# A change to a kernel

A Trainium2 kernel in Tile. Each change is traced through the code before it is run; then its result is given, and at the end why.

## The inputs

From the reference program:

~~~python
D_MODEL = 2048
BATCH = 1
SEQ = 256
DEPTH = 1
HEAD_DIM = 128
MIX_WIDTH = D_MODEL
MOBA_WIDTH = MIX_WIDTH // 2
MOBA_HEADS = MOBA_WIDTH // HEAD_DIM
MOBA_BLOCK = 256
MOBA_TOPK = 3
MOBA_QCHUNK = 32
DIFF_WIDTH = MIX_WIDTH - MOBA_WIDTH
DIFF_V_DIM = 2 * HEAD_DIM
DIFF_HEADS = DIFF_WIDTH // DIFF_V_DIM
DIFF_QK_DIM = HEAD_DIM
DIFF_QK_WIDTH = DIFF_HEADS * 2 * DIFF_QK_DIM
DIFF_QBLOCK = 128
IN_SIZES = (MOBA_WIDTH, MOBA_WIDTH, MOBA_WIDTH, DIFF_QK_WIDTH, DIFF_QK_WIDTH, DIFF_WIDTH)
IN_WIDTH = sum(IN_SIZES)
N_GROUPS = 4
EXPERTS_PER_GROUP = 8
N_EXPERTS = N_GROUPS * EXPERTS_PER_GROUP
EXPERT_TOPK = 2
D_EXPERT = D_MODEL // 4
RMS_EPS = 1e-6
ALIBI_MAX_BIAS = 8.0
kernel_name = "hymba_moba_diffattn_hmoe"
_drawn_inputs = setup_inputs
def setup_inputs(seed: int = 0) -> dict:
    key = jax.random.key(seed)
    ks = jax.random.split(key, 20)
    f32 = jnp.float32
    nrm = lambda k, shape, s: jax.random.normal(k, shape, f32) * s
    L = DEPTH
    return {
        "x": jax.random.normal(ks[0], (BATCH, SEQ, D_MODEL), f32),
        "norm_mix_w": 1.0 + nrm(ks[1], (L, D_MODEL), 0.02),
        "w_in": nrm(ks[2], (L, D_MODEL, IN_WIDTH), D_MODEL ** -0.5),
        "lambda_q1": nrm(ks[3], (L, DIFF_QK_DIM), 0.1),
        "lambda_k1": nrm(ks[4], (L, DIFF_QK_DIM), 0.1),
        "lambda_q2": nrm(ks[5], (L, DIFF_QK_DIM), 0.1),
        "lambda_k2": nrm(ks[6], (L, DIFF_QK_DIM), 0.1),
        "diff_subln_w": 1.0 + nrm(ks[7], (L, DIFF_V_DIM), 0.02),
        "w_out": nrm(ks[8], (L, MIX_WIDTH, D_MODEL), MIX_WIDTH ** -0.5),
        "norm_ffn_w": 1.0 + nrm(ks[9], (L, D_MODEL), 0.02),
        "w_router_group": nrm(ks[10], (L, D_MODEL, N_GROUPS), D_MODEL ** -0.5),
        "b_router_group": nrm(ks[11], (L, N_GROUPS), 0.01),
        "w_router_expert": nrm(ks[12], (L, D_MODEL, N_EXPERTS), D_MODEL ** -0.5),
        "b_router_expert": nrm(ks[13], (L, N_EXPERTS), 0.01),
        "w_gate": nrm(ks[14], (L, N_EXPERTS, D_MODEL, D_EXPERT), D_MODEL ** -0.5),
        "w_up": nrm(ks[15], (L, N_EXPERTS, D_MODEL, D_EXPERT), D_MODEL ** -0.5),
        "w_down": nrm(ks[16], (L, N_EXPERTS, D_EXPERT, D_MODEL), D_EXPERT ** -0.5),
        "norm_final_w": 1.0 + nrm(ks[17], (D_MODEL,), 0.02),
    }
def setup_inputs(seed=0):
    import zlib
    import numpy as np
    out = dict(_drawn_inputs(seed))
    spreads = {}
    factors = {'b_router_group': 8.0,
     'b_router_expert': 11.331,
     'norm_final_w': 22.642,
     'diff_subln_w': 3.133,
     'norm_ffn_w': 3.766}
    for name, (base, spread) in spreads.items():
        noise = np.random.default_rng([zlib.crc32(name.encode()), seed]).standard_normal(out[name].shape)
        drawn = base * np.exp(spread * noise) if base else spread * noise
        out[name] = __import__('jax').numpy.asarray(drawn.astype(out[name].dtype))
    for name, factor in factors.items():
        out[name] = (out[name] * factor).astype(out[name].dtype)
    return out
~~~

## The kernel

This version passes the check below. Parts that the changes do not touch are left out, as marked.

~~~python
from contextlib import ExitStack
import concourse.bass as bass
import concourse.tile as tile
from concourse import mybir
from concourse.bass import ds
from concourse.masks import make_identity
from concourse._compat import with_exitstack
F32 = mybir.dt.float32
F32R = mybir.dt.float32r
BF16 = mybir.dt.bfloat16
I32 = mybir.dt.int32
AF = mybir.ActivationFunctionType
ALU = mybir.AluOpType
AX = mybir.AxisListType
PSUM = bass.MemoryType.PSUM
P = 128
T = 256
NTT = T // P
D = 2048
NK = D // P
W_IN = 6144
CH = 512
NDC = D // CH
EPS = 1e-6
LAMBDA_INIT = 0.8 - 0.6
QSCALE = P ** -0.5
MASK = -1e30
NE = 32
NGRP = 4
EPG = 8
F = 512
NF = F // P
C = 32
EB = 4
NITEM = 16
N_RING = 12
QA, KA, VA, QB, KB, VB = (i * 1024 for i in range(6))
def row_broadcast(src, offset, n):
    return bass.AP(tensor=src.tensor, offset=src.offset + offset, ap=[[0, P], [1, n]])
@with_exitstack
def hybrid_trunk_kernel(ctx: ExitStack, tc: tile.TileContext, x, norm_mix_w, w_in, lambda_q1, lambda_k1,
                        lambda_q2, lambda_k2, diff_subln_w, w_out, norm_ffn_w, w_router_group,
                        b_router_group, w_router_expert, b_router_expert, w_gate, w_up, w_down,
                        norm_final_w, out):
    nc = tc.nc
    x, out, w_in, w_out = x[0], out[0], w_in[0], w_out[0]
    w_gate, w_up, w_down = w_gate[0], w_up[0], w_down[0]
    const = ctx.enter_context(tc.tile_pool(name="const", bufs=1))
    big = ctx.enter_context(tc.tile_pool(name="big", bufs=1))
    work = ctx.enter_context(tc.tile_pool(name="work", bufs=2))
    psum = ctx.enter_context(tc.tile_pool(name="psum", bufs=4, space=PSUM))
    uid = [0]
    def nm(s):
        uid[0] += 1
        return f"{s}_{uid[0]}"
    def ps(tag, shape):
        return psum.tile(shape, F32, tag=tag, name=nm("ps" + tag), bufs=4)
    def wt(tag, shape, dtype=F32, bufs=2):
        return work.tile(shape, dtype, tag=tag, name=nm(tag), bufs=bufs)
    def ring(shape, dtype=F32):
        return big.tile(shape, dtype, tag="ring", name=nm("ring"), bufs=N_RING)
    def ct(shape, name, dtype=F32):
        return const.tile(shape, dtype, name=name)
    def rsqrt(dst, v, tag):
        n = list(dst.shape)
        t = wt(tag, n, bufs=1)
        nc.vector.tensor_scalar(dst.bitcast(I32), v.bitcast(I32), -0.5, 1597463007.0, op0=ALU.mult, op1=ALU.add)
        for _ in range(3):
            nc.vector.tensor_mul(t, dst, dst)
            nc.vector.tensor_mul(t, t, v)
            nc.vector.tensor_scalar(t, t, -0.5, 1.5, op0=ALU.mult, op1=ALU.add)
            nc.vector.tensor_mul(dst, dst, t)
    xa = const.tile([P, NTT, D], F32, name="xa")
    x_v = x.rearrange("(a p) d -> p a d", p=P)
    def load_x(c):
        nc.sync.dma_start(xa[:, :, c * CH:(c + 1) * CH], x_v[:, :, c * CH:(c + 1) * CH])
    load_x(0)
    rows = wt("junk", [34, P], bufs=1)
    nc.scalar.dma_start(rows[0:16, :], norm_mix_w[0].rearrange("(k p) -> k p", p=P))
    nc.scalar.dma_start(rows[16:18, :], diff_subln_w[0].rearrange("(k p) -> k p", p=P))
    nc.scalar.dma_start(rows[18:34, :], norm_ffn_w[0].rearrange("(k p) -> k p", p=P))
    ident = ct([P, P], "ident")
    make_identity(nc, ident)
    cols = ct([P, 34], "cols")
    pc = ps("B", [P, 34])
    nc.tensor.transpose(pc, rows, ident[0:34, 0:34])
    nc.vector.tensor_copy(cols, pc)
    nmix, nsub, nffn = cols[:, 0:16], cols[:, 16:18], cols[:, 18:34]
    xh = [ring([P, 8, T], F32R) for _ in range(2)]
    xl = [ring([P, 8, T], F32R) for _ in range(2)]
    ssx = ct([P, NTT, NDC], "ssx")
    def x_chunk(c):
        for kp in range(2 * c, 2 * c + 2):
            pt = ps("B", [P, 2, T])
            for k in range(2):
                kt = 2 * kp + k
                for t in range(NTT):
                    nc.tensor.transpose(pt[:, k, t * P:(t + 1) * P], xa[:, t, kt * P:(kt + 1) * P], ident)
            for k in range(2):
                kt = 2 * kp + k
                h, l = xh[kt // 8][:, kt % 8, :], xl[kt // 8][:, kt % 8, :]
                nc.scalar.activation(h, pt[:, k, :], AF.Copy, scale=nmix[:, kt:kt + 1])
                nc.vector.scalar_tensor_tensor(l, pt[:, k, :], nmix[:, kt:kt + 1], h.bitcast(F32),
                                               op0=ALU.mult, op1=ALU.subtract)
    def x_stats(c):
        for t in range(NTT):
            junk = wt("junk", [P, CH], bufs=1)
            nc.scalar.activation(junk, xa[:, t, c * CH:(c + 1) * CH], AF.Square,
                                 accum_out=ssx[:, t, c:c + 1])
    def load_w(src, k0, c0, nk=4, parts=1):
        piece = ring([P, nk, CH])
        n = nk // parts
        for i in range(parts):
            nc.sync.dma_start(piece[:, i * n:(i + 1) * n, :],
                              src[(k0 + i * n) * P:(k0 + (i + 1) * n) * P, c0:c0 + CH]
                              .rearrange("(k p) c -> p k c", p=P))
        return piece
    def product(pts, lh, ll, piece, first, last):
        for kp in range(2):
            whl = wt("w8", [P, 2, 2, CH], F32R)
            wh, wl = whl[:, 0], whl[:, 1]
            w = piece[:, 2 * kp:2 * kp + 2, :]
            nc.scalar.activation(wh, w, AF.Copy)
            nc.vector.tensor_tensor(wl, w, wh.bitcast(F32), op=ALU.subtract)
            for k in range(2):
                kt = 2 * kp + k
                st, sp = first and kt == 0, last and kt == 3
                for t in range(NTT):
                    nc.tensor.matmul(pts[t], lh(kt, t), wh[:, k, :], start=st, stop=False)
                    nc.tensor.matmul(pts[t], lh(kt, t), wl[:, k, :], start=False, stop=False)
                    nc.tensor.matmul(pts[t], ll(kt, t), wh[:, k, :], start=False, stop=sp)
    def x_lhs(tiles, q):
        return lambda kt, t: tiles[(4 * q + kt) // 8][:, (4 * q + kt) % 8, t * P:(t + 1) * P]
    rstd = ct([P, NTT], "rstd")
    rstdq = ct([P, NTT], "rstdq")
    def make_rstd():
        v = wt("var", [P, NTT], bufs=1)
        nc.vector.tensor_reduce(v, ssx, axis=AX.X, op=ALU.add)
        nc.vector.tensor_scalar(v, v, 1.0 / D, EPS, op0=ALU.mult, op1=ALU.add)
        rsqrt(rstd, v, "rsq_a")
        nc.vector.tensor_scalar(rstdq, rstd, QSCALE, None, op0=ALU.mult)
    def project(col0, dst, scale, first=False):
        pts = [ps("A", [P, CH]) for _ in range(NTT)]
        for q in range(4):
            if first and q > 0:
                load_x(q)
            piece = load_w(w_in, 4 * q, col0, parts=2 if first and q == 0 else 1)
            if first:
                x_chunk(q)
            product(pts, x_lhs(xh, q), x_lhs(xl, q), piece, q == 0, q == 3)
        if first:
            for q in range(4):
                x_stats(q)
            make_rstd()
        for t in range(NTT):
            nc.scalar.activation(dst[:, t, :], pts[t], AF.Copy, scale=scale[:, t:t + 1])
    dist = ct([P, 3 * P], "dist")
    lam = ct([P, 1], "lam")
    def attention_consts():
        nc.gpsimd.iota(dist[:, 0:P], pattern=[[1, P]], base=0, channel_multiplier=-1,
                       allow_small_or_imprecise_dtypes=True)
        nc.gpsimd.iota(dist[:, P:3 * P], pattern=[[1, T]], base=-P, channel_multiplier=-1,
                       allow_small_or_imprecise_dtypes=True)
        nc.gpsimd.affine_select(dist[:, 0:P], dist[:, 0:P], pattern=[[-1, P]], compare_op=ALU.is_ge,
                                fill=MASK, base=0, channel_multiplier=1)
        nc.gpsimd.affine_select(dist[:, P:3 * P], dist[:, P:3 * P], pattern=[[-1, T]], compare_op=ALU.is_ge,
                                fill=MASK, base=P, channel_multiplier=1)
        lv = wt("junk", [P, 4, P], bufs=1)
        for i, v in enumerate((lambda_q1, lambda_q2, lambda_k1, lambda_k2)):
            nc.scalar.dma_start(lv[:, i, :], row_broadcast(v, 0, P))
        nc.vector.tensor_mul(lv[:, 0:2, :], lv[:, 0:2, :], lv[:, 2:4, :])
        ls = wt("lams", [P, 2], bufs=1)
        nc.vector.tensor_reduce(ls, lv[:, 0:2, :], axis=AX.X, op=ALU.add)
        nc.scalar.activation(ls, ls, AF.Exp)
        nc.vector.tensor_sub(lam, ls[:, 0:1], ls[:, 1:2])
        nc.vector.tensor_scalar(lam, lam, LAMBDA_INIT, None, op0=ALU.add)
    QT = (slice(0, P), slice(P, 3 * P))
    def bias_of(slope):
        b = wt("bias", [P, 3 * P])
        nc.gpsimd.tensor_scalar(b, dist, slope, None, op0=ALU.mult)
        return b
    def softmax(qk, c0, bias):
        pt = ps("B", [P, 2, T])
        for i in range(2):
# ... lines 185 to 188 left out
        sc = ps("B", [P, 3 * P])
# ... lines 190 to 192 left out
        mx = wt("smax", [P, NTT], bufs=4)
# ... lines 194 to 203 left out
    def transposed(pr):
        pt = ps("B", [P, 3, P])
        for i in range(3):
            nc.tensor.transpose(pt[:, i, :], pr[:, i * P:(i + 1) * P], ident)
        aT = wt("aT", [P, 3, P])
        nc.scalar.activation(aT, pt, AF.Copy)
        return aT
    def moba_head(qk, v, j, slope, mx, ft):
        pr, rs = softmax(qk, j * P, bias_of(slope))
        for t in range(NTT):
            nc.vector.tensor_scalar(pr[:, QT[t]], pr[:, QT[t]], rs[:, t:t + 1], None, op0=ALU.mult)
        aT = transposed(pr)
        po = ps("B", [P, T])
        nc.tensor.matmul(po, v[:, 0, j * P:(j + 1) * P], aT[:, 0:2, :].rearrange("p a t -> p (a t)"),
                         start=True, stop=False)
        nc.tensor.matmul(po[:, P:T], v[:, 1, j * P:(j + 1) * P], aT[:, 2, :], start=False, stop=True)
        nc.scalar.activation(mx[:, 0, ft, :], po, AF.Copy)
        nc.vector.tensor_tensor(mx[:, 1, ft, :], po, mx[:, 0, ft, :].bitcast(F32), op=ALU.subtract)
    def diff_head(qk, v, j, slope, mx, ft):
        bias = bias_of(slope)
        p1, r1 = softmax(qk, 2 * j * P, bias)
# ... lines 225 to 232 left out
        po = ps("B", [P, NTT, 2 * P])
# ... lines 234 to 247 left out
        pt = ps("B", [P, 2, T])
# ... lines 249 to 256 left out
    def projections(cq, ck, cv, first=False):
        qk = big.tile([P, 2, NTT, CH], F32, tag="qk", name=nm("qk"), bufs=2)
        v = big.tile([P, NTT, CH], F32, tag="v", name=nm("v"), bufs=2)
        project(cq, qk[:, 0], rstdq, first)
        project(ck, qk[:, 1], rstd)
        project(cv, v, rstd)
        return qk, v
    def attention(kind, half, qk, v):
        mx = big.tile([P, 2, 4, T], F32R, tag="mx", name=nm("mx"), bufs=3)
        if kind == "diff":
            for j in range(2):
                diff_head(qk, v, j, 2.0 ** (-2 * (2 * half + j + 1)), mx, 2 * j)
        else:
            for j in range(4):
                moba_head(qk, v, j, 2.0 ** (-(4 * half + j + 1)), mx, j)
        return mx
    def out_product(mx, ft0, done=None):
        for dc in range(NDC):
            pts = [ps("A", [P, CH]) for _ in range(NTT)]
            piece = load_w(w_out, ft0, dc * CH)
            product(pts, lambda kt, t: mx[:, 0, kt, t * P:(t + 1) * P],
                    lambda kt, t: mx[:, 1, kt, t * P:(t + 1) * P], piece, True, True)
            for t in range(NTT):
                xs = xa[:, t, dc * CH:(dc + 1) * CH]
                nc.vector.tensor_add(xs, xs, pts[t])
            if done is not None:
                done(dc)
    wrs = ct([P, NK, 36], "wrs")
    bias36 = ct([P, 36], "bias36")
    nfp = ct([P, NK], "nfp")
    iota1 = ct([P, P], "iota1")
    desc8 = ct([P, NE], "desc8")
    desc4 = ct([P, NGRP], "desc4")
    sel36 = ct([P, 36], "sel36")
    before = ct([P, P], "before", BF16)
    ones = ct([P, P], "ones", BF16)
    upto = ct([NE, NE], "upto")
    def router_consts():
        nc.gpsimd.dma_start(wrs[:, :, 0:4], w_router_group[0].rearrange("(k p) g -> p k g", p=P))
        nc.gpsimd.dma_start(wrs[:, :, 4:36], w_router_expert[0].rearrange("(k p) g -> p k g", p=P))
        nc.vector.tensor_tensor(wrs, wrs, nffn[:, :, None].to_broadcast([P, NK, 36]), op=ALU.mult)
        nc.gpsimd.dma_start(bias36[:, 0:4], row_broadcast(b_router_group, 0, 4))
        nc.gpsimd.dma_start(bias36[:, 4:36], row_broadcast(b_router_expert, 0, NE))
        nc.gpsimd.dma_start(nfp, norm_ffn_w[0].rearrange("(p k) -> p k", k=NK))
        kw = dict(allow_small_or_imprecise_dtypes=True)
        nc.gpsimd.iota(iota1, pattern=[[1, P]], base=1, channel_multiplier=0, **kw)
        nc.gpsimd.iota(desc8, pattern=[[0, NGRP], [-1, EPG]], base=EPG, channel_multiplier=0, **kw)
        nc.gpsimd.iota(desc4, pattern=[[-1, NGRP]], base=NGRP, channel_multiplier=0, **kw)
        nc.vector.tensor_add(sel36, ident[:, 0:36], ident[:, 64:100])
        nc.vector.memset(ones, 1.0)
        nc.gpsimd.affine_select(before, ones, pattern=[[1, P]], compare_op=ALU.is_gt, fill=0.0,
                                base=0, channel_multiplier=-1)
        ones_f = wt("ones_f", [NE, NE], bufs=1)
        nc.vector.memset(ones_f, 1.0)
        nc.gpsimd.affine_select(upto, ones_f, pattern=[[1, NE]], compare_op=ALU.is_ge, fill=0.0,
                                base=0, channel_multiplier=-1)
    ss2 = ct([P, NTT, NDC], "ss2")
    pl = [None]
    def router_chunk(dc):
        if dc == 0:
            pl[0] = ps("B", [P, T])
        for kp in range(2 * dc, 2 * dc + 2):
            pt = ps("B", [P, 2, T])
# ... lines 320 to 333 left out
    rstd2 = ct([P, NTT], "rstd2")
    hp = []
    comb = ct([P, NTT, NGRP, EPG], "comb")
    mask = ct([P, NTT, NGRP, EPG], "mask", BF16)
    posm = ct([P, NTT, NE], "posm")
    def bc(ap, shape):
        while len(ap.shape) < len(shape):
            ap = ap[..., None]
        return ap.to_broadcast(shape)
    def route():
        v = wt("var", [P, NTT], bufs=1)
        nc.vector.tensor_reduce(v, ss2, axis=AX.X, op=ALU.add)
        nc.vector.tensor_scalar(v, v, 1.0 / D, EPS, op0=ALU.mult, op1=ALU.add)
        rsqrt(rstd2, v, "rsq_a")
        lgT = wt("qkT", [P, T])
        nc.vector.memset(lgT, 0.0)
        for k in range(2):
            nc.vector.tensor_copy(lgT[64 * k:64 * k + 36, :], pl[0][64 * k:64 * k + 36, :])
        for t in range(NTT):
            h = big.tile([P, NK, P], F32, tag="mx", name=nm("hp"), bufs=3)
            nc.scalar.activation(h, xa[:, t, :].rearrange("t (p k) -> t k p", k=NK), AF.Copy,
                                 scale=rstd2[:, t:t + 1])
            hp.append(h)
        pg = ps("B", [P, NTT, 36])
        for t in range(NTT):
            nc.tensor.matmul(pg[:, t, :], lgT[:, t * P:(t + 1) * P], sel36, start=True, stop=True)
        lg = wt("lg", [P, NTT, 36], bufs=1)
        for t in range(NTT):
            nc.vector.scalar_tensor_tensor(lg[:, t, :], pg[:, t, :], rstd2[:, t:t + 1], bias36,
                                           op0=ALU.mult, op1=ALU.add)
        S4, S8 = [P, NTT, NGRP], [P, NTT, NGRP, EPG]
        def r4(name):
            return wt("r_" + name, S4, bufs=1)
        def r8(name):
            return wt("r_" + name, S8, bufs=1)
        d8 = desc8[:, None, :].to_broadcast([P, NTT, NE])
        def flat(ap):
            return ap.rearrange("p a g e -> p a (g e)")
        ex = wt("r_ex", [P, NTT, 2, NGRP], bufs=1)
        el = lg[:, :, 4:36].rearrange("p a (g e) -> p a g e", e=EPG)
        m1 = r4("m1")
        nc.vector.tensor_reduce(m1, el, axis=AX.X, op=ALU.max)
        es = r8("es")
        nc.vector.tensor_tensor(es, el, bc(m1, S8), op=ALU.subtract)
        oh1 = r8("oh1")
        nc.vector.scalar_tensor_tensor(flat(oh1), flat(es), 0.0, d8, op0=ALU.is_equal, op1=ALU.mult)
        q1 = r4("q1")
        nc.vector.tensor_reduce(q1, oh1, axis=AX.X, op=ALU.max)
        nc.vector.tensor_tensor(oh1, oh1, bc(q1, S8), op=ALU.is_equal)
        nc.vector.scalar_tensor_tensor(flat(es), flat(oh1), MASK, flat(es), op0=ALU.mult, op1=ALU.add)
        m2 = ex[:, :, 1, :]
        nc.vector.tensor_reduce(m2, es, axis=AX.X, op=ALU.max)
# ... lines 386 to 389 left out
        oh2 = r8("oh2")
        nc.vector.tensor_tensor(oh2, es, bc(m2, S8), op=ALU.is_equal)
        nc.vector.tensor_tensor(flat(oh2), flat(oh2), d8, op=ALU.mult)
        nc.vector.tensor_reduce(q1, oh2, axis=AX.X, op=ALU.max)
        nc.vector.tensor_tensor(oh2, oh2, bc(q1, S8), op=ALU.is_equal)
        ohg = r4("ohg")
        nc.vector.scalar_tensor_tensor(ohg, gs, 0.0, desc4[:, None, :].to_broadcast(S4),
                                       op0=ALU.is_equal, op1=ALU.mult)
        nc.vector.tensor_reduce(gm, ohg, axis=AX.X, op=ALU.max)
        nc.vector.tensor_tensor(ohg, ohg, bc(gm, S4), op=ALU.is_equal)
        both = r8("both")
        nc.vector.tensor_add(both, oh1, oh2)
        nc.vector.tensor_tensor(mask, both, bc(ohg, S8), op=ALU.mult)
        pp = ps("B", [P, NTT, NE])
        m_of = [mask[:, t].rearrange("p g e -> p (g e)") for t in range(NTT)]
        nc.tensor.matmul(pp[:, 0, :], before, m_of[0], start=True, stop=True)
        nc.tensor.matmul(pp[:, 1, :], ones, m_of[0], start=True, stop=False)
        nc.tensor.matmul(pp[:, 1, :], before, m_of[1], start=False, stop=True)
        nc.vector.scalar_tensor_tensor(posm, pp, 1.0, mask.rearrange("p a g e -> p a (g e)"),
                                       op0=ALU.add, op1=ALU.mult)
        nc.scalar.activation(ex, ex, AF.Exp)
        gsum = wt("r_gsum", [P, NTT], bufs=1)
        nc.vector.tensor_reduce(gsum, ex[:, :, 0, :], axis=AX.X, op=ALU.add)
        w1, w2 = r4("w1"), r4("w2")
        nc.vector.tensor_scalar(w1, ex[:, :, 1, :], 1.0, None, op0=ALU.add)
        nc.vector.tensor_tensor(w1, w1, bc(gsum, S4), op=ALU.mult)
        nc.vector.reciprocal(w1, w1)
        nc.vector.tensor_mul(w1, w1, ohg)
        nc.vector.tensor_mul(w2, w1, ex[:, :, 1, :])
        nc.vector.tensor_tensor(comb, oh1, bc(w1, S8), op=ALU.mult)
        nc.vector.tensor_tensor(oh2, oh2, bc(w2, S8), op=ALU.mult)
# ... lines 421 to 424 left out
    def overflow_table():
        pcn = ps("B", [NE, 1])
        for t in range(NTT):
            nc.tensor.matmul(pcn, mask[:, t].rearrange("p g e -> p (g e)"), ones[:, 0:1],
                             start=t == 0, stop=t == NTT - 1)
        n = wt("o_n", [NE, 1], bufs=1)
        nc.vector.tensor_copy(n, pcn)
        ext = wt("o_ext", [NE, 2], bufs=1)
        nc.vector.tensor_scalar(ext[:, 0:1], n, float(C), None, op0=ALU.is_gt)
        nc.vector.tensor_scalar(ext[:, 1:2], n, float(C + P), None, op0=ALU.is_gt)
        nc.vector.tensor_add(n, ext[:, 0:1], ext[:, 1:2])
        rhs = wt("o_rhs", [NE, 2, NE], bufs=1)
        nc.vector.tensor_copy(rhs[:, 0, :], upto)
        nc.vector.tensor_copy(rhs[:, 1, :], ident[0:NE, 0:NE])
        lhs = wt("bias", [NE, P])
        nc.vector.tensor_copy(lhs, n.to_broadcast([NE, P]))
        po = ps("B", [P, 2, NE])
        nc.tensor.matmul(po, lhs, rhs, start=True, stop=True)
        cum = wt("o_cum", [P, 2, NE], bufs=1)
        nc.vector.tensor_copy(cum, po)
        S = [P, NITEM, NE]
        idx = iota1[:, 0:NITEM]
        hit = wt("junk", S, bufs=1)
        nc.vector.tensor_tensor(hit, cum[:, 0:1, :].to_broadcast(S), bc(idx, S), op=ALU.is_lt)
        fe = wt("o_fe", [P, NITEM], bufs=1)
        nc.vector.tensor_reduce(fe, hit, axis=AX.X, op=ALU.add)
        nc.vector.tensor_scalar(fe, fe, float(NE - 1), None, op0=ALU.min)
        nc.vector.tensor_copy(item_e, fe[0:1, :])
        nc.vector.tensor_copy(nitem, cum[0:1, 0, NE - 1:NE])
        nc.vector.tensor_tensor(hit, hit, cum[:, 1:2, :].to_broadcast(S), op=ALU.mult)
        nc.vector.tensor_reduce(fe, hit, axis=AX.X, op=ALU.add)
        nc.vector.tensor_sub(fe, idx, fe)
        nc.vector.tensor_scalar(item_r, fe, -float(P), float(P - C), op0=ALU.mult, op1=ALU.add)
    def gather(sel):
        hT = big.tile([P, NK, P], F32, tag="qk", name=nm("hT"), bufs=2)
        for g in range(4):
            pt = ps("B", [P, 4, P])
            for k in range(4):
                for t in range(NTT):
                    nc.tensor.matmul(pt[:, k, :], hp[t][:, 4 * g + k, :], sel[:, t, :],
                                     start=t == 0, stop=t == NTT - 1)
            nc.vector.tensor_tensor(hT[:, 4 * g:4 * g + 4, :], pt, bc(nfp[:, 4 * g:4 * g + 4], [P, 4, P]),
                                    op=ALU.mult)
        return hT
    def scatter_matrix(sel, weight, wshape):
        sw = wt("prob", [P, NTT, P], bufs=3)
        nc.vector.tensor_tensor(sw.rearrange("p a (j s) -> p a j s", j=wshape[2]),
                                sel.rearrange("p a (j s) -> p a j s", j=wshape[2]), weight, op=ALU.mult)
        pt = ps("B", [P, T])
        for t in range(NTT):
            nc.tensor.transpose(pt[:, t * P:(t + 1) * P], sw[:, t, :], ident)
        swT = wt("aT", [P, T])
        nc.scalar.activation(swT, pt, AF.Copy)
        return swT
    def scatter(swT, y):
        for t in range(NTT):
            for dc in range(NDC):
                po = ps("A", [P, CH])
                nc.tensor.matmul(po, swT[:, t * P:(t + 1) * P], y[:, dc * CH:(dc + 1) * CH],
                                 start=True, stop=True)
                xs = xa[:, t, dc * CH:(dc + 1) * CH]
                nc.vector.tensor_add(xs, xs, po)
    def silu_mul(a, u, shape):
        e = wt("bias", shape)
        nc.scalar.activation(e, a, AF.Exp, scale=-1.0)
        nc.vector.tensor_scalar(e, e, 1.0, None, op0=ALU.add)
        nc.vector.reciprocal(e, e)
        act = wt("ob", shape)
        nc.vector.tensor_tensor(act, e, a, op=ALU.mult)
        nc.vector.tensor_tensor(act, act, u, op=ALU.mult)
        return act
    def gu_view(w, e):
        return w[e].rearrange("(p k) f -> p k f", k=NK)
    def d_view(e):
        return w_down[e].rearrange("(f p) d -> p f d", p=P)
    def load_expert(e):
        g, u = [], []
        for i in range(4):
            for lst, w in ((g, w_gate), (u, w_up)):
                piece = ring([P, 4, F])
                nc.sync.dma_start(piece, gu_view(w, e)[:, 4 * i:4 * i + 4, :])
                lst.append(piece)
        d = []
        for f in range(NF):
            piece = ring([P, D])
            nc.sync.dma_start(piece, d_view(e)[:, f, :])
            d.append(piece)
        return g, u, d
    def expert(hT, j, weights, y):
        g, u, d = weights
        H = F // 2
        pgu = ps("B", [P, H])
        for k in range(NK):
            for i, w in enumerate((g, u)):
                for h in range(2):
                    q = 32 * (2 * i + h)
                    nc.tensor.matmul(pgu[q:q + C, :], hT[:, k, j * C:(j + 1) * C],
                                     w[k // 4][:, k % 4, h * H:(h + 1) * H], start=k == 0, stop=k == NK - 1)
        gu = wt("qkT", [P, H])
        nc.scalar.activation(gu, pgu, AF.Copy)
        pt = ps("B", [P, 2, 4, C])
        for c in range(2):
            nc.tensor.transpose(pt[:, c], gu[:, c * P:(c + 1) * P], ident)
        act = silu_mul(pt[:, :, 0:2, :], pt[:, :, 2:4, :], [P, 2, 2, C])
        py = ps("B", [P, CH])
        for f in range(NF):
            for dc in range(NDC):
                nc.tensor.matmul(py[32 * dc:32 * dc + C, :], act[:, f % 2, f // 2, :],
                                 d[f][:, dc * CH:(dc + 1) * CH], start=f == 0, stop=f == NF - 1)
        for dc in range(NDC):
            dst = y[j * C:(j + 1) * C, dc * CH:(dc + 1) * CH]
            if dc % 2:
                nc.vector.tensor_copy(dst, py[32 * dc:32 * dc + C, :])
            else:
                nc.scalar.activation(dst, py[32 * dc:32 * dc + C, :], AF.Copy)
    def select(first_e):
        sel = wt("prob", [P, NTT, P], bufs=3)
        shape = [P, NTT, EB, C]
        nc.vector.tensor_tensor(sel.rearrange("p a (j s) -> p a j s", j=EB),
                                iota1[:, None, None, 0:C].to_broadcast(shape),
                                bc(posm[:, :, first_e:first_e + EB], shape), op=ALU.is_equal)
        return sel
    comb_f = comb.rearrange("p a g e -> p a (g e)")
    def expert_group(first_e, weights):
        shape = [P, NTT, EB, C]
        sel = select(first_e)
        hT = gather(sel)
        swT = scatter_matrix(sel, bc(comb_f[:, :, first_e:first_e + EB], shape), shape)
        y = wt("w8", [P, D])
        for j in range(EB):
            expert(hT, j, weights(first_e + j), y)
        scatter(swT, y)
    def overflow_item(i):
        e = nc.values_load(item_e[0:1, ds(i, 1)], min_val=0, max_val=NE - 1)
        pos = wt("o_pos", [P, NTT, 1], bufs=1)
        cw = wt("o_cw", [P, NTT, 1], bufs=1)
        sh = wt("o_sh", [P, 1], bufs=1)
        nc.vector.tensor_copy(pos, posm[:, :, ds(e, 1)])
        nc.vector.tensor_copy(cw, comb_f[:, :, ds(e, 1)])
        nc.vector.tensor_copy(sh, item_r[:, ds(i, 1)])
        nc.vector.tensor_scalar(pos, pos, sh, None, op0=ALU.add)
        sel = wt("prob", [P, NTT, P], bufs=3)
        shape = [P, NTT, 1, P]
        nc.vector.tensor_tensor(sel, iota1[:, None, :].to_broadcast([P, NTT, P]),
                                pos.to_broadcast([P, NTT, P]), op=ALU.is_equal)
        hT = gather(sel)
        swT = scatter_matrix(sel, bc(cw, shape), shape)
        pa, pu = ps("A", [P, F]), ps("A", [P, F])
        for q in range(4):
            for pt, w in ((pa, w_gate), (pu, w_up)):
                piece = ring([P, 4, F])
                nc.sync.dma_start(piece, w[ds(e, 1)].rearrange("o (p k) f -> p (o k) f", k=NK)[:, 4 * q:4 * q + 4, :])
                for k in range(4):
                    kt = 4 * q + k
                    nc.tensor.matmul(pt, hT[:, kt, :], piece[:, k, :], start=kt == 0, stop=kt == NK - 1)
        acts = []
        for pt in (pa, pu):
            s = big.tile([P, F], F32, tag="v", name=nm("s"), bufs=2)
            nc.scalar.activation(s, pt, AF.Copy)
            acts.append(s)
        pts = [ps("A", [P, NF, P]) for _ in range(2)]
        for s, pt in zip(acts, pts):
            for f in range(NF):
                nc.tensor.transpose(pt[:, f, :], s[:, f * P:(f + 1) * P], ident)
        sg = acts[0].rearrange("p (f s) -> p f s", f=NF)
        act = acts[1].rearrange("p (f s) -> p f s", f=NF)
        nc.scalar.activation(sg, pts[0], AF.Exp, scale=-1.0)
        nc.vector.tensor_scalar(sg, sg, 1.0, None, op0=ALU.add)
        nc.vector.reciprocal(sg, sg)
        nc.vector.tensor_tensor(act, sg, pts[0], op=ALU.mult)
        nc.vector.tensor_tensor(act, act, pts[1], op=ALU.mult)
        py = [ps("A", [P, CH]) for _ in range(NDC)]
        for f in range(NF):
            piece = ring([P, D])
            nc.sync.dma_start(piece, w_down[ds(e, 1)].rearrange("o (f p) d -> p (o f) d", p=P)[:, f, :])
            for dc in range(NDC):
                nc.tensor.matmul(py[dc], act[:, f, :], piece[:, dc * CH:(dc + 1) * CH],
                                 start=f == 0, stop=f == NF - 1)
        y = wt("w8", [P, D])
        for dc in range(NDC):
            nc.scalar.activation(y[:, dc * CH:(dc + 1) * CH], py[dc], AF.Copy)
        scatter(swT, y)
    ssf = ct([P, NTT, NDC], "ssf")
    def final_norm(wfin):
        for t in range(NTT):
            for dc in range(NDC):
                junk = wt("junk", [P, CH], bufs=1)
                nc.scalar.activation(junk, xa[:, t, dc * CH:(dc + 1) * CH], AF.Square,
                                     accum_out=ssf[:, t, dc:dc + 1])
            v = wt("varf", [P, 1])
            nc.vector.tensor_reduce(v, ssf[:, t, :], axis=AX.X, op=ALU.add)
            nc.vector.tensor_scalar(v, v, 1.0 / D, EPS, op0=ALU.mult, op1=ALU.add)
            r = wt("rstdf", [P, 1])
            rsqrt(r, v, "rsq_f")
            for dc in range(NDC):
                s = slice(dc * CH, (dc + 1) * CH)
                nc.vector.scalar_tensor_tensor(xa[:, t, s], xa[:, t, s], r, wfin[:, s],
                                               op0=ALU.mult, op1=ALU.mult)
                nc.sync.dma_start(out[t * P:(t + 1) * P, s], xa[:, t, s])
    qkv = projections(QB, KB, VB, first=True)
    attention_consts()
    router_consts()
    mx0 = attention("diff", 0, *qkv)
    qkv = projections(QB + CH, KB + CH, VB + CH)
    mx1 = attention("diff", 1, *qkv)
    out_product(mx0, 8)
    qkv = projections(QA, KA, VA)
    mx2 = attention("moba", 0, *qkv)
    out_product(mx1, 12)
    qkv = projections(QA + CH, KA + CH, VA + CH)
    mx3 = attention("moba", 1, *qkv)
    out_product(mx2, 0)
    out_product(mx3, 4, router_chunk)
    route()
    overflow_table()
    for e in range(0, NE - EB, EB):
        expert_group(e, load_expert)
    wfin = big.tile([P, D], F32, tag="mx", name="wfin", bufs=3)
    nc.gpsimd.dma_start(wfin, row_broadcast(norm_final_w, 0, D))
    expert_group(NE - EB, load_expert)
    n = nc.values_load(nitem, min_val=0, max_val=NITEM)
    with tc.For_i(0, n, 1) as i:
        overflow_item(i)
    final_norm(wfin)
_INS = ['x', 'norm_mix_w', 'w_in', 'lambda_q1', 'lambda_k1', 'lambda_q2', 'lambda_k2', 'diff_subln_w', 'w_out',
        'norm_ffn_w', 'w_router_group', 'b_router_group', 'w_router_expert', 'b_router_expert', 'w_gate', 'w_up',
        'w_down', 'norm_final_w']
_OUTS = [((1, 256, 2048), 'float32')]
def kernel(**inputs):
    import numpy as _np
    import concourse.bacc as _bacc
    import concourse.tile as _tile
    from concourse import mybir as _mybir
# ... lines 658 to 660 left out
    for name in _INS:
        a = _np.ascontiguousarray(inputs[name])
        arrays[f"in_{name}_dram"] = a
        args.append(nc.dram_tensor(f"in_{name}_dram", a.shape, _mybir.dt.from_np(a.dtype), kind="ExternalInput").ap())
    for i, (shape, dtype) in enumerate(_OUTS):
        dt = _mybir.dt.from_np(_np.dtype(dtype))
        args.append(nc.dram_tensor(f"out_{i}_dram", shape, dt, kind="ExternalOutput").ap())
    with _tile.TileContext(nc) as tc:
        hybrid_trunk_kernel(tc, *args)
    r = _run(nc, [arrays], core_ids=[0])
    got = tuple(r.results[0][f"out_{i}_dram"] for i in range(len(_OUTS)))
    return got[0]
~~~

## The check

Each version is built for the chip and then run in the instruction-level simulator with its race detector on. The run must end, and the outputs must be finite and agree with the reference within bounds. A version can fail by a data race, a semaphore race, a deadlock, NaN or inf, wrong values, a read of memory that it has not written, or a refusal by the build. The simulator fills memory that was never written with NaN and refuses most reads of bytes that still belong to an earlier tile. Tile gives a tile its slot at its first write; tiles of one tag take their slots in the order in which the code first writes them, while other ready work may be reordered; a deadlock over slots is found when the kernel is built.

## Change 1, to the kernel above

~~~diff
--- before.py
+++ after.py
@@ -33,7 +33,7 @@
 C = 32
 EB = 4
 NITEM = 16
-N_RING = 12
+N_RING = 13
 QA, KA, VA, QB, KB, VB = (i * 1024 for i in range(6))
 def row_broadcast(src, offset, n):
     return bass.AP(tensor=src.tensor, offset=src.offset + offset, ap=[[0, P], [1, n]])
@@ -70,22 +70,31 @@
             nc.vector.tensor_mul(t, t, v)
             nc.vector.tensor_scalar(t, t, -0.5, 1.5, op0=ALU.mult, op1=ALU.add)
             nc.vector.tensor_mul(dst, dst, t)
+    def load(dst, src):
+        tc.keep_in_program_order(nc.sync.dma_start(dst, src))
     xa = const.tile([P, NTT, D], F32, name="xa")
     x_v = x.rearrange("(a p) d -> p a d", p=P)
     def load_x(c):
-        nc.sync.dma_start(xa[:, :, c * CH:(c + 1) * CH], x_v[:, :, c * CH:(c + 1) * CH])
+        load(xa[:, :, c * CH:(c + 1) * CH], x_v[:, :, c * CH:(c + 1) * CH])
     load_x(0)
-    rows = wt("junk", [34, P], bufs=1)
-    nc.scalar.dma_start(rows[0:16, :], norm_mix_w[0].rearrange("(k p) -> k p", p=P))
-    nc.scalar.dma_start(rows[16:18, :], diff_subln_w[0].rearrange("(k p) -> k p", p=P))
-    nc.scalar.dma_start(rows[18:34, :], norm_ffn_w[0].rearrange("(k p) -> k p", p=P))
     ident = ct([P, P], "ident")
     make_identity(nc, ident)
-    cols = ct([P, 34], "cols")
-    pc = ps("B", [P, 34])
-    nc.tensor.transpose(pc, rows, ident[0:34, 0:34])
-    nc.vector.tensor_copy(cols, pc)
-    nmix, nsub, nffn = cols[:, 0:16], cols[:, 16:18], cols[:, 18:34]
+    ones_r = ct([P, P], "ones_r")
+    nc.vector.memset(ones_r, 1.0)
+    cols = ct([P, 2, 22], "cols")
+    def columns(i, vectors):
+        n = sum(v.shape[1] for v in vectors) // P
+        rows = wt("junk", [n, P], bufs=1)
+        r = 0
+        for v in vectors:
+            k = v.shape[1] // P
+            nc.scalar.dma_start(rows[r:r + k, :], v[0].rearrange("(k p) -> k p", p=P))
+            r += k
+        pc = ps("B", [P, n])
+        nc.tensor.transpose(pc, rows, ident[0:n, 0:n])
+        nc.vector.tensor_copy(cols[:, i, 0:n], pc)
+    columns(0, [norm_mix_w])
+    nmix, nffn, nsub = cols[:, 0, 0:16], cols[:, 1, 0:16], cols[:, 1, 16:18]
     xh = [ring([P, 8, T], F32R) for _ in range(2)]
     xl = [ring([P, 8, T], F32R) for _ in range(2)]
     ssx = ct([P, NTT, NDC], "ssx")
@@ -105,15 +114,15 @@
     def x_stats(c):
         for t in range(NTT):
             junk = wt("junk", [P, CH], bufs=1)
-            nc.scalar.activation(junk, xa[:, t, c * CH:(c + 1) * CH], AF.Square,
-                                 accum_out=ssx[:, t, c:c + 1])
+            tc.keep_in_program_order(
+                nc.scalar.activation(junk, xa[:, t, c * CH:(c + 1) * CH], AF.Square,
+                                     accum_out=ssx[:, t, c:c + 1]))
     def load_w(src, k0, c0, nk=4, parts=1):
         piece = ring([P, nk, CH])
         n = nk // parts
         for i in range(parts):
-            nc.sync.dma_start(piece[:, i * n:(i + 1) * n, :],
-                              src[(k0 + i * n) * P:(k0 + (i + 1) * n) * P, c0:c0 + CH]
-                              .rearrange("(k p) c -> p k c", p=P))
+            load(piece[:, i * n:(i + 1) * n, :],
+                 src[(k0 + i * n) * P:(k0 + (i + 1) * n) * P, c0:c0 + CH].rearrange("(k p) c -> p k c", p=P))
         return piece
     def product(pts, lh, ll, piece, first, last):
         for kp in range(2):
@@ -165,13 +174,13 @@
                                 fill=MASK, base=0, channel_multiplier=1)
         nc.gpsimd.affine_select(dist[:, P:3 * P], dist[:, P:3 * P], pattern=[[-1, T]], compare_op=ALU.is_ge,
                                 fill=MASK, base=P, channel_multiplier=1)
-        lv = wt("junk", [P, 4, P], bufs=1)
-        for i, v in enumerate((lambda_q1, lambda_q2, lambda_k1, lambda_k2)):
-            nc.scalar.dma_start(lv[:, i, :], row_broadcast(v, 0, P))
-        nc.vector.tensor_mul(lv[:, 0:2, :], lv[:, 0:2, :], lv[:, 2:4, :])
+        columns(1, [norm_ffn_w, diff_subln_w, lambda_q1, lambda_q2, lambda_k1, lambda_k2])
+        lv = wt("lamv", [P, 2], bufs=1)
+        nc.vector.tensor_mul(lv, cols[:, 1, 18:20], cols[:, 1, 20:22])
+        pv = ps("B", [P, 2])
+        nc.tensor.matmul(pv, ones_r, lv, start=True, stop=True)
         ls = wt("lams", [P, 2], bufs=1)
-        nc.vector.tensor_reduce(ls, lv[:, 0:2, :], axis=AX.X, op=ALU.add)
-        nc.scalar.activation(ls, ls, AF.Exp)
+        nc.scalar.activation(ls, pv, AF.Exp)
         nc.vector.tensor_sub(lam, ls[:, 0:1], ls[:, 1:2])
         nc.vector.tensor_scalar(lam, lam, LAMBDA_INIT, None, op0=ALU.add)
     QT = (slice(0, P), slice(P, 3 * P))
@@ -262,7 +271,7 @@
         project(cv, v, rstd)
         return qk, v
     def attention(kind, half, qk, v):
-        mx = big.tile([P, 2, 4, T], F32R, tag="mx", name=nm("mx"), bufs=3)
+        mx = big.tile([P, 2, 4, T], F32R, tag="mx", name=nm("mx"), bufs=2)
         if kind == "diff":
             for j in range(2):
                 diff_head(qk, v, j, 2.0 ** (-2 * (2 * half + j + 1)), mx, 2 * j)
@@ -292,12 +301,12 @@
     ones = ct([P, P], "ones", BF16)
     upto = ct([NE, NE], "upto")
     def router_consts():
-        nc.gpsimd.dma_start(wrs[:, :, 0:4], w_router_group[0].rearrange("(k p) g -> p k g", p=P))
-        nc.gpsimd.dma_start(wrs[:, :, 4:36], w_router_expert[0].rearrange("(k p) g -> p k g", p=P))
-        nc.vector.tensor_tensor(wrs, wrs, nffn[:, :, None].to_broadcast([P, NK, 36]), op=ALU.mult)
-        nc.gpsimd.dma_start(bias36[:, 0:4], row_broadcast(b_router_group, 0, 4))
-        nc.gpsimd.dma_start(bias36[:, 4:36], row_broadcast(b_router_expert, 0, NE))
-        nc.gpsimd.dma_start(nfp, norm_ffn_w[0].rearrange("(p k) -> p k", k=NK))
+        load(wrs[:, :, 0:4], w_router_group[0].rearrange("(k p) g -> p k g", p=P))
+        load(wrs[:, :, 4:36], w_router_expert[0].rearrange("(k p) g -> p k g", p=P))
+        nc.gpsimd.tensor_tensor(wrs, wrs, nffn[:, :, None].to_broadcast([P, NK, 36]), op=ALU.mult)
+        load(bias36[:, 0:4], row_broadcast(b_router_group, 0, 4))
+        load(bias36[:, 4:36], row_broadcast(b_router_expert, 0, NE))
+        load(nfp, norm_ffn_w[0].rearrange("(p k) -> p k", k=NK))
         kw = dict(allow_small_or_imprecise_dtypes=True)
         nc.gpsimd.iota(iota1, pattern=[[1, P]], base=1, channel_multiplier=0, **kw)
         nc.gpsimd.iota(desc8, pattern=[[0, NGRP], [-1, EPG]], base=EPG, channel_multiplier=0, **kw)
@@ -350,10 +359,12 @@
         for k in range(2):
             nc.vector.tensor_copy(lgT[64 * k:64 * k + 36, :], pl[0][64 * k:64 * k + 36, :])
         for t in range(NTT):
-            h = big.tile([P, NK, P], F32, tag="mx", name=nm("hp"), bufs=3)
-            nc.scalar.activation(h, xa[:, t, :].rearrange("t (p k) -> t k p", k=NK), AF.Copy,
-                                 scale=rstd2[:, t:t + 1])
-            hp.append(h)
+            hp.append(big.tile([P, NK, P], F32, tag="mx", name=nm("hp"), bufs=2))
+        for g in range(4):
+            for t in range(NTT):
+                nc.scalar.activation(hp[t][:, 4 * g:4 * g + 4, :],
+                                     xa[:, t, :].rearrange("t (p k) -> t k p", k=NK)[:, 4 * g:4 * g + 4, :],
+                                     AF.Copy, scale=rstd2[:, t:t + 1])
         pg = ps("B", [P, NTT, 36])
         for t in range(NTT):
             nc.tensor.matmul(pg[:, t, :], lgT[:, t * P:(t + 1) * P], sel36, start=True, stop=True)
@@ -407,6 +418,11 @@
         nc.tensor.matmul(pp[:, 1, :], before, m_of[1], start=False, stop=True)
         nc.vector.scalar_tensor_tensor(posm, pp, 1.0, mask.rearrange("p a g e -> p a (g e)"),
                                        op0=ALU.add, op1=ALU.mult)
+        return ex, oh1, oh2, ohg
+    def route_weights(ex, oh1, oh2, ohg):
+        S4, S8 = [P, NTT, NGRP], [P, NTT, NGRP, EPG]
+        def r4(name):
+            return wt("r_" + name, S4, bufs=1)
         nc.scalar.activation(ex, ex, AF.Exp)
         gsum = wt("r_gsum", [P, NTT], bufs=1)
         nc.vector.tensor_reduce(gsum, ex[:, :, 0, :], axis=AX.X, op=ALU.add)
@@ -457,7 +473,7 @@
         nc.vector.tensor_scalar(item_r, fe, -float(P), float(P - C), op0=ALU.mult, op1=ALU.add)
     def gather(sel):
         hT = big.tile([P, NK, P], F32, tag="qk", name=nm("hT"), bufs=2)
-        for g in range(4):
+        def quarter(g):
             pt = ps("B", [P, 4, P])
             for k in range(4):
                 for t in range(NTT):
@@ -465,7 +481,7 @@
                                      start=t == 0, stop=t == NTT - 1)
             nc.vector.tensor_tensor(hT[:, 4 * g:4 * g + 4, :], pt, bc(nfp[:, 4 * g:4 * g + 4], [P, 4, P]),
                                     op=ALU.mult)
-        return hT
+        return hT, quarter
     def scatter_matrix(sel, weight, wshape):
         sw = wt("prob", [P, NTT, P], bufs=3)
         nc.vector.tensor_tensor(sw.rearrange("p a (j s) -> p a j s", j=wshape[2]),
@@ -497,24 +513,28 @@
         return w[e].rearrange("(p k) f -> p k f", k=NK)
     def d_view(e):
         return w_down[e].rearrange("(f p) d -> p f d", p=P)
-    def load_expert(e):
-        g, u = [], []
+    def load_expert(e, n_now=12):
+        parts, todo = ([], [], []), []
+        def one(lst, src, shape):
+            piece = ring(shape)
+            load(piece, src)
+            lst.append(piece)
         for i in range(4):
-            for lst, w in ((g, w_gate), (u, w_up)):
-                piece = ring([P, 4, F])
-                nc.sync.dma_start(piece, gu_view(w, e)[:, 4 * i:4 * i + 4, :])
-                lst.append(piece)
-        d = []
+            for lst, w in ((parts[0], w_gate), (parts[1], w_up)):
+                todo.append((lst, gu_view(w, e)[:, 4 * i:4 * i + 4, :], [P, 4, F]))
         for f in range(NF):
-            piece = ring([P, D])
-            nc.sync.dma_start(piece, d_view(e)[:, f, :])
-            d.append(piece)
-        return g, u, d
-    def expert(hT, j, weights, y):
-        g, u, d = weights
+            todo.append((parts[2], d_view(e)[:, f, :], [P, D]))
+        for t in todo[:n_now]:
+            one(*t)
+        rest = todo[n_now:]
+        return parts if not rest else (*parts, lambda: [one(*t) for t in rest])
+    def expert_act(hT, j, weights, quarter=None):
+        g, u = weights[:2]
         H = F // 2
         pgu = ps("B", [P, H])
         for k in range(NK):
+            if quarter is not None and k % 4 == 0:
+                quarter(k // 4)
             for i, w in enumerate((g, u)):
                 for h in range(2):
                     q = 32 * (2 * i + h)
@@ -525,12 +545,18 @@
         pt = ps("B", [P, 2, 4, C])
         for c in range(2):
             nc.tensor.transpose(pt[:, c], gu[:, c * P:(c + 1) * P], ident)
-        act = silu_mul(pt[:, :, 0:2, :], pt[:, :, 2:4, :], [P, 2, 2, C])
+        return silu_mul(pt[:, :, 0:2, :], pt[:, :, 2:4, :], [P, 2, 2, C])
+    def expert_down(act, weights):
+        if len(weights) > 3:
+            weights[3]()
+        d = weights[2]
         py = ps("B", [P, CH])
         for f in range(NF):
             for dc in range(NDC):
                 nc.tensor.matmul(py[32 * dc:32 * dc + C, :], act[:, f % 2, f // 2, :],
                                  d[f][:, dc * CH:(dc + 1) * CH], start=f == 0, stop=f == NF - 1)
+        return py
+    def place(py, j, y):
         for dc in range(NDC):
             dst = y[j * C:(j + 1) * C, dc * CH:(dc + 1) * CH]
             if dc % 2:
@@ -545,14 +571,20 @@
                                 bc(posm[:, :, first_e:first_e + EB], shape), op=ALU.is_equal)
         return sel
     comb_f = comb.rearrange("p a g e -> p a (g e)")
-    def expert_group(first_e, weights):
+    def expert_group(first_e, loaded, after_first=None, last=False):
         shape = [P, NTT, EB, C]
         sel = select(first_e)
-        hT = gather(sel)
-        swT = scatter_matrix(sel, bc(comb_f[:, :, first_e:first_e + EB], shape), shape)
+        hT, quarter = gather(sel)
         y = wt("w8", [P, D])
+        swT = None
         for j in range(EB):
-            expert(hT, j, weights(first_e + j), y)
+            w = loaded.pop(first_e + j, None) or load_expert(first_e + j)
+            act = expert_act(hT, j, w, quarter if j == 0 else None)
+            if j == 0:
+                if after_first is not None:
+                    after_first()
+                swT = scatter_matrix(sel, bc(comb_f[:, :, first_e:first_e + EB], shape), shape)
+            place(expert_down(act, w), j, y)
         scatter(swT, y)
     def overflow_item(i):
         e = nc.values_load(item_e[0:1, ds(i, 1)], min_val=0, max_val=NE - 1)
@@ -567,13 +599,15 @@
         shape = [P, NTT, 1, P]
         nc.vector.tensor_tensor(sel, iota1[:, None, :].to_broadcast([P, NTT, P]),
                                 pos.to_broadcast([P, NTT, P]), op=ALU.is_equal)
-        hT = gather(sel)
+        hT, quarter = gather(sel)
+        for g in range(4):
+            quarter(g)
         swT = scatter_matrix(sel, bc(cw, shape), shape)
         pa, pu = ps("A", [P, F]), ps("A", [P, F])
         for q in range(4):
             for pt, w in ((pa, w_gate), (pu, w_up)):
                 piece = ring([P, 4, F])
-                nc.sync.dma_start(piece, w[ds(e, 1)].rearrange("o (p k) f -> p (o k) f", k=NK)[:, 4 * q:4 * q + 4, :])
+                load(piece, w[ds(e, 1)].rearrange("o (p k) f -> p (o k) f", k=NK)[:, 4 * q:4 * q + 4, :])
                 for k in range(4):
                     kt = 4 * q + k
                     nc.tensor.matmul(pt, hT[:, kt, :], piece[:, k, :], start=kt == 0, stop=kt == NK - 1)
@@ -596,7 +630,7 @@
         py = [ps("A", [P, CH]) for _ in range(NDC)]
         for f in range(NF):
             piece = ring([P, D])
-            nc.sync.dma_start(piece, w_down[ds(e, 1)].rearrange("o (f p) d -> p (o f) d", p=P)[:, f, :])
+            load(piece, w_down[ds(e, 1)].rearrange("o (f p) d -> p (o f) d", p=P)[:, f, :])
             for dc in range(NDC):
                 nc.tensor.matmul(py[dc], act[:, f, :], piece[:, dc * CH:(dc + 1) * CH],
                                  start=f == 0, stop=f == NF - 1)
@@ -618,7 +652,7 @@
             rsqrt(r, v, "rsq_f")
             for dc in range(NDC):
                 s = slice(dc * CH, (dc + 1) * CH)
-                nc.vector.scalar_tensor_tensor(xa[:, t, s], xa[:, t, s], r, wfin[:, s],
+                nc.vector.scalar_tensor_tensor(xa[:, t, s], xa[:, t, s], r, wfin[dc // 2][:, (dc % 2) * CH:(dc % 2 + 1) * CH],
                                                op0=ALU.mult, op1=ALU.mult)
                 nc.sync.dma_start(out[t * P:(t + 1) * P, s], xa[:, t, s])
     qkv = projections(QB, KB, VB, first=True)
@@ -635,16 +669,21 @@
     mx3 = attention("moba", 1, *qkv)
     out_product(mx2, 0)
     out_product(mx3, 4, router_chunk)
-    route()
-    overflow_table()
-    for e in range(0, NE - EB, EB):
-        expert_group(e, load_expert)
-    wfin = big.tile([P, D], F32, tag="mx", name="wfin", bufs=3)
-    nc.gpsimd.dma_start(wfin, row_broadcast(norm_final_w, 0, D))
-    expert_group(NE - EB, load_expert)
+    routed = route()
+    def after_first():
+        route_weights(*routed)
+        overflow_table()
+    expert_group(0, {}, after_first)
+    for e in range(EB, NE - EB, EB):
+        expert_group(e, {})
+    ahead = {NE - EB: load_expert(NE - EB, N_RING - 2)}
     n = nc.values_load(nitem, min_val=0, max_val=NITEM)
     with tc.For_i(0, n, 1) as i:
         overflow_item(i)
+    wfin = [big.tile([P, D // 2], F32, tag="v", name=nm("wfin"), bufs=2) for _ in range(2)]
+    for i in range(2):
+        nc.gpsimd.dma_start(wfin[i], row_broadcast(norm_final_w, i * (D // 2), D // 2))
+    expert_group(NE - EB, ahead, last=True)
     final_norm(wfin)
 _INS = ['x', 'norm_mix_w', 'w_in', 'lambda_q1', 'lambda_k1', 'lambda_q2', 'lambda_k2', 'diff_subln_w', 'w_out',
         'norm_ffn_w', 'w_router_group', 'b_router_group', 'w_router_expert', 'b_router_expert', 'w_gate', 'w_up',
@@ -665,7 +704,7 @@
     for i, (shape, dtype) in enumerate(_OUTS):
         dt = _mybir.dt.from_np(_np.dtype(dtype))
         args.append(nc.dram_tensor(f"out_{i}_dram", shape, dt, kind="ExternalOutput").ap())
-    with _tile.TileContext(nc) as tc:
+    with _tile.TileContext(nc, schedule_with_timeline_sim=True) as tc:
         hybrid_trunk_kernel(tc, *args)
     r = _run(nc, [arrays], core_ids=[0])
     got = tuple(r.results[0][f"out_{i}_dram"] for i in range(len(_OUTS)))
~~~

### Trace

1. The hunks in order.
 - `N_RING` goes 12 to 13 (tag `ring`, 8 KiB slots).
 - `load` wraps sync DMAs in `tc.keep_in_program_order`. `rows` becomes `columns(i, vectors)` with `cols` [P,2,22], and `ones_r` is added.
 - `x_stats` is wrapped; `load_w` uses `load`.
 - Lambda goes through `columns(1, ...)` and a matmul into `pv`.
 - Tag `mx` goes from 3 to 2 slots.
 - Router loads move to sync, and the `wrs` multiply moves to GpSimd.
 - `hp` is written in quarters.
 - `route` is split; `route_weights` is new.
 - `gather` returns `quarter`; `load_expert` gains `n_now`; `expert` is split in three; `expert_group` takes `loaded` and `after_first`.
 - `overflow_item` uses `quarter` and `load`.
 - `wfin` becomes two tiles of tag `v`; the last group moves behind the loop.
 - The context gets `schedule_with_timeline_sim=True`.

2. Columns. Are the indices right, and is each column written before its first read? `columns(0,[norm_mix_w])` has n = 2048/128 = 16, so `cols[:,0,0:16]` is written, and `nmix` reads exactly that. `columns(1, ...)` has 16+2+1+1+1+1 = 22 rows. `nffn` is columns 0:16, `nsub` 16:18, q1 and q2 18:20, k1 and k2 20:22. `rows` has n partitions and all of them are filled, so the transpose with `ident[0:n,0:n]` reads no unwritten byte. `nffn` is first read in `router_consts`, called after `attention_consts`; `nsub`'s use lies in left-out lines of `diff_head`, also called later. The `cols` slots 0:16 and 0:22 cover every column that the printed lines name; columns 16:22 of row 0 have no printed reader.

3. Lambda. `lv` is [P,2], q1·k1 and q2·k2 along partitions. `matmul(pv, ones_r, lv)` computes ones.T @ lv, so each partition receives both sums; `ones_r` is F32 and was memset to 1.0. ScalarE may read PSUM, so `activation(ls, pv, AF.Exp)` is legal. The result equals the old row sum up to rounding.

4. Router constants. `nc.gpsimd.tensor_tensor(wrs, wrs, nffn...)` has only SBUF operands, and the Trainium skill's bar on GpSimd concerns PSUM. The writer of `wrs` is a tracked DMA. The sync loads cast nothing (F32 to F32), so the hardware descriptor path accepts them. The `wrs` load has 16 runs on each of 128 partitions, 2048 descriptors over 16 engines, far below 65,535.

5. Tag `mx` with two slots. Can its waits form a cycle? mx0 takes slot 0 and mx1 slot 1. mx2 needs `out_product(mx0, 8)`, which stands earlier in the code; mx3 needs `out_product(mx1, 12)`, also earlier. hp0 and hp1 need `out_product(mx2, 0)` and `out_product(mx3, 4, ...)`, both earlier. The quarter loop writes hp0 then hp1 first, at g = 0. After that both stay live to the last `quarter`, and no third `mx` tile exists, because `wfin` left the tag. Every release precedes its claimant in program order, so no cycle forms here, even with loads pinned to that order.

6. hp contents: g = 0..3 covers k columns 0:4, 4:8, 8:12, 12:16 for both t. The slice after `"t (p k) -> t k p"` selects the same elements as the old single write. `scatter` later overwrites `xa`; Tile's access tracking orders that after these reads.

7. Quarters inside `expert_act`. At k = 0, 4, 8, 12, `quarter(k//4)` writes `hT[:,4g:4g+4,:]`, and the matmuls that follow read `hT[:,k,...]` for the same g. For j = 1..3 all of hT is filled. Does interleaving upset accumulation in `pgu`? `pt` is a different live tile of tag `B`, hence another bank. A start matmul clears bits in its own bank and the quadrants it writes; the four `pgu` groups sit at partitions 0, 32, 64, 96. One slot for `pgu` leaves three for the `pt` tiles, so slots suffice.

8. The split of `route`. `route_weights` reads ex, oh1, oh2, ohg as arguments and defines S4, S8 and r4; `bc`, `comb` are outer names. The `r_` tags have a single tile each, so holding them over expert 0's activations starves nothing. Lines 421 to 424 are left out and not judged. `comb` is written in `after_first` before `scatter_matrix` reads it; `posm`, which `select` needs, is finished in `route`. `overflow_table` takes a `bias` tile after silu's `e` is finished, and silu's `act` is of tag `ob`, which nothing printed in `after_first` claims. That ordering holds.

9. Ring and the ahead load. Ordinary experts: 12 pieces, 13 slots; the next expert's second piece onward waits for releases by earlier matmuls. `load_expert(28, 11)` takes the 8 gate/up pieces and 3 down pieces. Could the loop lack slots? 13 − 11 = 2 remain, and each loop piece is used up right after its load: first trip q=0 gate and up, middle trips rotate, last is f=3 down. After the loop, `weights[3]()` in `expert_down` loads the 12th piece, appending to the same list object `parts[2]` that `weights[2]` names, before `d[f]` is indexed. Its slot is one of the two the loop freed. Experts 29 to 31 load 12 as usual. `loaded.pop(28, None)` yields a 4-tuple, truthy; `weights[:2]` still gives g and u.

10. The order of the loop. Overflow items read `hp`, `posm`, `comb`, `item_e`, `item_r`, all complete by then. They add to `xa`, as the last group does; the sums commute. hT in the loop uses tag `qk`, two slots. Pieces loaded before the loop and consumed after it cross the back-edge barrier; Tile generates the semaphores for that, as it did for the old `wfin`, loaded before and read after the loop.

11. `wfin`. Each tile is [P,1024], 4 KiB, equal to the `v` slot [P,2,512]. The loop's `s` tiles are finished before the DMAs. Halves start at 0 and 1024; chunk dc reads `wfin[dc//2]` at (dc%2)·512, so dc = 3 gives element 1536. Correct.

12. Space. Ring +8 KiB and `mx` −8 KiB cancel. `ones_r` adds 512 bytes, `cols` 40, `lamv` 8 before padding: growth under 1 KiB. The full total cannot be formed, since tags in `softmax` and `diff_head` are left out, so a little risk stays.

13. Pinned order. `load` and `x_stats` are kept in code order. If that order were even one chain across both engines, each slot wait still points to code that stands earlier: junk's previous holder is `columns(0)`, and ring holders are earlier products. The exact behaviour of the call is the builder's and is not judged.

14. Weighing. No printed line gives a fault. The riskiest new access is the set of 11 ring pieces held over the loop. It is closed by `load_expert(NE - EB, N_RING - 2)`, which leaves two slots for the loop, and by the deferred twelfth load in `expert_down`. Remaining doubts are SBUF space and the scheduler options. The forecast is a pass.

Verdict before the run: it passes the check (chance of passing: 82 in 100).

### Result

The version deadlocked.

~~~text
DeadlockException: Deadlock detected!
Tile ring_1168_7327 (needed by I-7242, BassTileLoopBlock from kernel.py::681) is waiting for a slot of tag 'ring' of pool 'big' (bufs=13); only 11 of that tag's slots are held (by ring_1143_7206, ring_1144_7208, ring_1145_7210, ring_1146_7212, ring_1147_7214, ring_1148_7216, ring_1149_7218, ring_1150_7220, ring_1151_7222, ring_1152_7224, ring_1153_7226), but this control-flow block can't start until as many are free as its body uses.
If the tiles on a line above must be live at the same time, raise bufs= for their tag or give some of them another tag.
  line 707, in kernel: with _tile.TileContext(nc, schedule_with_timeline_sim=True) as tc:
~~~

## Trying a fix

The message says that `ring_1168_7327`, the first `ring` piece of `overflow_item`, is needed by a `BassTileLoopBlock`. Of 13 slots, 11 are held by `ring_1143` to `ring_1153`, the pieces of `load_expert(NE - EB, N_RING - 2)`. Their readers stand in the last `expert_group`, behind the loop. The block must find as many slots free as its body uses: 8 gate and up pieces plus 4 down pieces make 12 tiles, and 2 slots are free. Reuse between pieces inside the body does not help it start. The early `ahead` load set this off. A repair must give the loop pieces slots that the held weights do not occupy. Tag `w8` has two 8 KiB slots, free by then, so the ahead load stays and no space is added.

~~~diff
--- before.py
+++ after.py
@@ -607,5 +607,5 @@
         for q in range(4):
             for pt, w in ((pa, w_gate), (pu, w_up)):
-                piece = ring([P, 4, F])
+                piece = wt("w8", [P, 4, F])
                 load(piece, w[ds(e, 1)].rearrange("o (p k) f -> p (o k) f", k=NK)[:, 4 * q:4 * q + 4, :])
                 for k in range(4):
@@ -630,5 +630,5 @@
         py = [ps("A", [P, CH]) for _ in range(NDC)]
         for f in range(NF):
-            piece = ring([P, D])
+            piece = wt("w8", [P, D])
             load(piece, w_down[ds(e, 1)].rearrange("o (f p) d -> p (o f) d", p=P)[:, f, :])
             for dc in range(NDC):
~~~

The loop body then claims no `ring` slot, so the 11 held pieces cannot block it. Its 12 pieces and then `y` rotate through the two `w8` slots; each claimant waits only for readers that stand earlier, and the previous group's `y` ends in `scatter`. Both shapes fill 8 KiB, so space does not grow. The remaining risks are the unseen space total and a second fault behind the deadlock, such as the pinned loads inside the loop. A pass is likely. Chance of passing: 83 in 100.

The patched version passed the check.

The run confirms that the loop can start once its 12 weight pieces leave `ring`; the patched version was not run on a chip. It does not show how many `ring` slots the block demanded. The demand is not simply the number of tiles: the patched body makes 13 `w8` tiles a trip and passes with that tag's two slots. For the check the patch cures the fault and keeps the ahead load. It gives up the two spare `ring` slots during the loop, and `y` now shares `w8` with the pieces. Giving up the `ahead` load is another place, not tried here, at the cost of early loads.

## Why change 1 failed

The rule comes from the message: a control-flow block cannot start until as many slots of a tag are free as its body uses. The loop waited for slots that only code behind it releases, and that code waits for the loop. Before the change every expert was consumed before the loop, so no `ring` piece was held across it.

On a chip. The build stops while the instructions are being ordered, so no program exists and nothing reaches a chip.

The trace in hindsight. Step 9 met the right place and closed it wrongly: "13 − 11 = 2 remain, and each loop piece is used up right after its load". It assumed that slots rotate inside a loop body as they do in straight code, and did not check what a block needs before it starts. The comparison to make was between the 2 free slots and the slots that the body uses for the 12 `ring` tiles of `overflow_item`.

Step 13 is false too: "each slot wait still points to code that stands earlier" does not hold for the loop, whose slots are released by the last `expert_group`.

Step 10 asked only about the back-edge barrier and semaphores for pieces held over the loop, not about slots, and the old `wfin` it cited was a tile of tag `mx`, which the loop does not allocate. Step 14 named the risk correctly, but "No printed line gives a fault" is false, and so is its claim that leaving two slots for the loop closes the risk. The patched version keeps the 11 early pieces and passes, so holding them was a fault only because the loop drew on the same tag.

To carry over. When tiles of a tag are loaded before a Tile loop and read after it, compare the slots left free with the slots of that tag that the loop body uses. The block needs them before it starts, so rotation in straight code is no proof. The body may make more tiles than the tag has slots, as the patched body does with `w8`, when no tile of that tag is held over the loop.
